# A change to a kernel

A Trainium2 kernel in raw Bass. Each change is traced through the code before it is run; then its result is given, and at the end why.

## The inputs

From the reference program:

~~~python
D_MODEL = 1024
BATCH = 1
SEQ = 512
DEPTH = 2
EXPAND = 2
D_INNER = EXPAND * D_MODEL
N_MEM = 256
EPS = 1e-6
NEG = -1e30
BIG = 1e30
POOL_WINDOWS = (2, 4, 8, 16)
POOL_WIDTH = 3 * D_INNER // 8
POOL_GROUP = POOL_WIDTH // len(POOL_WINDOWS)
RET_HEADS = 4
RET_DK = 128
RET_DV = 192
RET_CHUNK = 128
ROPE_BASE = 10000.0
MEM_HEADS = 4
MEM_DH = 128
MEM_WIDTH = MEM_HEADS * MEM_DH
NSA_HEADS = 12
NSA_KV = 2
NSA_HPG = NSA_HEADS // NSA_KV
NSA_DH = 128
CMP_BLOCK = 32
CMP_STRIDE = 16
CMP_HIDDEN = 256
SLC_BLOCK = 64
SLC_TOPK = 8
WINDOW = 512
NSA_QBLOCK = 32
REL_BUCKETS = 32
REL_MAX_DIST = 128
EVEN_SPLITS = (POOL_WIDTH, RET_HEADS * RET_DK, RET_HEADS * RET_DK, RET_HEADS * RET_DV, MEM_WIDTH, D_INNER)
ODD_SPLITS = (NSA_HEADS * NSA_DH,) + (NSA_KV * NSA_DH,) * 6 + (3 * NSA_HEADS, MEM_WIDTH, D_INNER)
EVEN_COLS = sum(EVEN_SPLITS)
ODD_COLS = sum(ODD_SPLITS)
DEPTH_2 = 1
FOURIER_WIDTH = D_MODEL // 2
FOURIER_GROUPS = 4
SSM_WIDTH = D_MODEL // 2
SSM_GROUP_CH = 16
def setup_inputs(seed=0):
    out = dict(first_inputs(seed))
    for name, value in second_inputs(seed + 1).items():
        if name != "x":
            out[name + "_2"] = value
    return out
def setup_inputs(seed=0):
    import zlib
    import numpy as np
    out = dict(_drawn_inputs(seed))
    spreads = {}
    factors = {'mem_norm_g': 5.456,
     'od_cmp_pe': 2.803,
     'od_cmp_b1': 46.024,
     'mix_norm_g_2': 2.912,
     'ssm_A_re_2': 64.0,
     'router_group_b_2': 15.666,
     'router_expert_b_2': 20.141,
     'final_norm_g_2': 8.107,
     'ssm_B_re_2': 2.764,
     'ssm_B_im_2': 2.688,
     'ssm_C_re_2': 2.878,
     'ssm_C_im_2': 2.97,
     'ffn_norm_g_2': 4.013}
    for name, (base, spread) in spreads.items():
        noise = np.random.default_rng([zlib.crc32(name.encode()), seed]).standard_normal(out[name].shape)
        drawn = base * np.exp(spread * noise) if base else spread * noise
        out[name] = __import__('jax').numpy.asarray(drawn.astype(out[name].dtype))
    for name, factor in factors.items():
        out[name] = (out[name] * factor).astype(out[name].dtype)
    return out
~~~

## The kernel

This version passes the check below. Parts that the changes do not touch are left out, as marked.

~~~python
from contextlib import ExitStack, contextmanager
import numpy as np
import concourse.bass as bass
from concourse import mybir
ALU = mybir.AluOpType
ACT = mybir.ActivationFunctionType
AX_X = mybir.AxisListType.X
F32 = mybir.dt.float32
F32R = mybir.dt.float32r
I32 = mybir.dt.int32
U32 = mybir.dt.uint32
P = 128
S = 512
NT = S // P
D = 1024
KD = D // P
EPS = 1e-6
BIG = 1e30
POOL_W, N_WIN = 768, 4
WINDOWS = (2, 4, 8, 16)
PG = POOL_W // N_WIN
PH = PG // 2
RH, RDK, RDV = 4, 128, 192
MH, MDH, N_MEM = 4, 128, 256
# ... lines 25 to 27 left out
NH, NKV, DH = 12, 2, 128
# ... lines 29 to 34 left out
GP = SG // 2
# ... lines 36 to 49 left out
U0 = Y0 + 8192
Z0 = U0 + 8192
# ... lines 52 to 55 left out
def shape_constants():
# ... lines 57 to 70 left out
    band = []
# ... lines 72 to 102 left out
def view(k, off, *shape):
    n = int(np.prod(shape))
    ap = [t[:, off - lo:off - lo + n] for lo, hi, t in k.mem if lo <= off and off + n <= hi][0]
    if len(shape) == 2:
        return ap.rearrange("p (a b) -> p a b", a=shape[0])
    if len(shape) == 3:
        return ap.rearrange("p (a b c) -> p a b c", a=shape[0], b=shape[1])
    if len(shape) == 4:
        return ap.rearrange("p (a b c d) -> p a b c d", a=shape[0], b=shape[1], c=shape[2])
    return ap
# ... lines 113 to 126 left out
        self.sem, self.n = sem, 0
    def inc(self, ins, by=1):
# ... lines 129 to 156 left out
        self.ps = ctx.enter_context(nc.psum_tensor("ps", [P, 8, 512], F32))
# ... lines 158 to 167 left out
        self.misc = C0 + 256
    def lasting_sem(self, name):
        return self.ctx.enter_context(self.nc.semaphore(name))
    def sem(self, name):
        s = self.nc.alloc_semaphore(name)
        self.phase_sems.append(s)
        return s
# ... lines 175 to 190 left out
    def link(self, eng, ins, which=None):
        c = which or self.dve_step
        c.inc(ins)
        eng.wait_ge(c.sem, c.n)
# ... lines 195 to 227 left out
        use = PHASES.index(k.chunks[n][0])
# ... lines 229 to 243 left out
        self.i, self.n, self.what, self.col, self.width, self.turned, self.t = i, n, what, col, width, turned, t
        self.last, self.done, self.evac, self.place = last, done, evac, place
        self.bank = i % 8
# ... lines 247 to 249 left out
    for c, (what, lo, n, turned) in enumerate(table):
# ... lines 251 to 293 left out
        self.what, self.col, self.width, self.turned, self.t = what, col, width, turned, t
        self.evac, self.place, self.bank = evac, place, 4 * (block % 2) + t
class SplitProjection:
    def __init__(self, k, name, table, src, on_act=(), after=None):
        self.k, self.after = k, after
# ... lines 299 to 303 left out
        for n, (what, lo, w, turned) in enumerate(self.table):
# ... lines 305 to 325 left out
    def sync(self, sp, begun=0):
# ... lines 327 to 332 left out
    def scalar_split(self, act, n):
        if n < len(self.table):
            act.wait_ge(self.loaded[n % 2], 16 * (n // 2 + 1))
            if n >= 2:
                act.wait_ge(self.group_done, self.upto[n - 2])
            elif self.after:
                act.wait_ge(self.after.group_done, self.after.upto[n - 2])
            act.copy(self.part(n, 0), self.raw(n)).then_inc(self.high, 1)
    def vector_split(self, dve, n):
        if n < len(self.table):
            dve.wait_ge(self.high, n + 1)
            dve.tensor_tensor(self.part(n, 1), self.raw(n), self.part(n, 0).bitcast(F32),
                              ALU.subtract).then_inc(self.low, 1)
# ... lines 346 to 378 left out
class Norm:
    def __init__(self, k, name, src, T, uT=None, gT=None, scratch=None, stat=0, prior=None, dst=None):
# ... lines 381 to 384 left out
        self.sd = k.stat[:, stat + 2 * T:stat + 3 * T]
        self.rs = k.stat[:, stat + 3 * T:stat + 4 * T]
        self.squared, self.mean, self.root = k.sem(name + "_squared"), k.sem(name + "_mean"), k.sem(name + "_root")
        self.normed, self.turned, self.ready = k.sem(name + "_normed"), k.sem(name + "_turned"), k.sem(name + "_uT")
        self.low = k.sem(name + "_low_ready")
        self.prior = prior
    def scalar_sums(self, act, loaded=None):
        for m in range(self.T):
# ... lines 393 to 396 left out
            ins = act.activation(self.scratch, self.src[:, m, :], ACT.Square, accum_out=self.ss[:, m:m + 1])
            ins.then_inc(self.squared, 1)
    def vector_mean(self, dve):
        dve.wait_ge(self.squared, self.T)
        dve.tensor_scalar(self.ms, self.ss, 1.0 / D, EPS, ALU.mult, ALU.add).then_inc(self.mean, 1)
    def scalar_root(self, act):
        act.wait_ge(self.mean, 1)
        act.activation(self.sd, self.ms, ACT.Sqrt).then_inc(self.root, 1)
    def vector_scale(self, dve):
        dve.wait_ge(self.root, 1)
        self.k.link(dve, dve.reciprocal(self.rs, self.sd))
        for m in range(self.T):
            dve.tensor_scalar(self.dst[:, m, :], self.src[:, m, :], self.rs[:, m:m + 1], None,
                              ALU.mult).then_inc(self.normed, 1)
    def tensor_turn(self, pe, normed=None):
        if normed is None:
            pe.wait_ge(self.normed, self.T)
# ... lines 414 to 424 left out
    def scalar_high(self, act):
        for kk in range(KD):
            act.wait_ge(self.turned, kk + 1)
            act.activation(self.k.u_parts[:, 0, kk, :], self.k.ps[:, kk, :], ACT.Copy,
                           scale=self.gT[:, kk:kk + 1]).then_inc(self.ready, 1)
    def vector_low(self, dve):
        for kk in range(KD):
            dve.wait_ge(self.ready, kk + 1)
            dve.scalar_tensor_tensor(out=self.k.u_parts[:, 1, kk, :], in0=self.k.ps[:, kk, :],
                                     scalar=self.gT[:, kk:kk + 1], in1=self.k.u_parts[:, 0, kk, :].bitcast(F32),
                                     op0=ALU.mult, op1=ALU.subtract).then_inc(self.low, 1)
    def scalar_out(self, act):
        for kk in range(KD):
            act.wait_ge(self.turned, (kk | 1) + 1)
            act.activation(self.uT[:, kk, :], self.turned_to(kk), ACT.Copy,
                           scale=self.gT[:, kk:kk + 1]).then_inc(self.ready, 1)
class TileNorm:
# ... lines 442 to 445 left out
        self.normed = [view(k, Y0 + 2048 * i + 1024, D) for i in range(2)]
        self.gains = [view(k, Y0 + 2048 * (2 + i) + 1024, D) for i in range(len(gains))]
        self.ss, self.sd, self.rs = ([k.stat[:, 12 * i + 4 * j:12 * i + 4 * j + 4] for i in range(2)] for j in range(3))
# ... lines 449 to 453 left out
    def sync(self, sp):
        for g, row in zip(self.gains, self.rows):
            sp.dma_start(g, row.to_broadcast([P, D])).then_inc(self.g_in, 16)
# ... lines 457 to 470 left out
    def scalar_high(self, act, t):
        for j in range(2):
            act.wait_ge(self.turned, 2 * t + j + 1)
            act.copy(self.k.u_parts[:, 0, 4 * j:4 * j + 4, t * P:(t + 1) * P], self.bank(t, j)).then_inc(self.high, 1)
# ... lines 475 to 515 left out
    def vector_low(self, dve, t):
        for j in range(2):
            dve.wait_ge(self.high, 2 * t + j + 1)
            dst = [self.k.u_parts[:, i, 4 * j:4 * j + 4, t * P:(t + 1) * P] for i in range(2)]
            dve.tensor_tensor(dst[1], self.bank(t, j), dst[0].bitcast(F32), ALU.subtract).then_inc(self.low, 1)
# ... lines 521 to 600 left out
def mem_in(k):
# ... lines 602 to 607 left out
    k.mv = [view(k, Z0 + 10240, MT, 512), view(k, Z0 + 12288, MT, 512)]
    const_loaded, ident_loaded, gain_loaded = (k.sem(n) for n in ("const_loaded", "ident_loaded", "gain_loaded"))
    pp = Prep(k)
    table, hot, tab = view(k, Y0 + 2048, NH), view(k, Y0 + 2064, 2048), view(k, Y0 + 4112, 2048)
# ... lines 612 to 618 left out
    with k.block() as block:
        @block.sync
        def _(sp):
# ... lines 622 to 648 left out
            sp.dma_start(k.bias_dram, tab[0:NH, :]).then_inc(k.bias_stored, 16)
            sp.wait_ge(pp.e_ok, 1)
            sp.dma_start(k.e_dram, view(k, Z0 + 1024, 4096)).then_inc(pp.stored, 16)
            sp.wait_ge(pp.c_out, 4)
            sp.dma_start(k.ct_dram, view(k, U0, 1024)).then_inc(pp.stored, 16)
            sp.wait_ge(pp.kept, 1)
            sp.dma_start(k.keep_dram, view(k, PREP, 2208)).then_inc(pp.stored, 16)
            sp.wait_ge(const_loaded, 16)
            sp.wait_ge(pp.stored, 48)
# ... lines 658 to 691 left out
        def _(act):
# ... lines 693 to 698 left out
            for c in range(2):
                act.wait_ge(t_done, c + 1)
                act.activation(tab[0:NH, 1024 * c:1024 * c + 1024].rearrange("p (c n) -> p c n", c=2),
                               k.ps[0:NH, 4 + 2 * c:6 + 2 * c, :], ACT.Copy, scale=-1.0).then_inc(t_out, 1)
# ... lines 703 to 709 left out
            for g in kv.groups:
                if g.evac == "act":
                    kv.wait_group(act, g)
                    dst = k.mv[g.what == "mv_o"]
                    act.activation(dst[:, g.t, :], k.ps[:, g.bank, :], ACT.Copy).then_inc(kv.emptied["act"], 1)
        @block.vector
        def _(dve):
# ... lines 717 to 725 left out
            def take_read_out():
                for i in range(4):
                    dve.wait_ge(pp.c_T, i + 1)
                    by_half = k.ps[:, (7, 0, 1, 2)[i], :].rearrange("p (q a c) -> p q a c", a=2, c=SC)
                    for a in range(2):
                        half = slice(SN * a, SN * (a + 1))
                        ins = dve.tensor_scalar(pp.CT[half, i // 2, GP * (i % 2):GP * (i % 2 + 1), :], by_half[half, :, a, :],
                                                (1.0, -1.0)[i // 2], None, ALU.mult)
                    ins.then_inc(pp.c_out, 1)
            dve.memset(table[NBUCKET:NBUCKET + 1, :], -BIG).then_inc(masked, 1)
            mine = [g for g in kv.groups if g.evac == "dve"]
            r = {n: pp.prm[:, i, :] for i, n in enumerate(
# ... lines 738 to 751 left out
            ts(r["n"], r["n"], ROUND, None, ALU.subtract)
# ... lines 753 to 760 left out
            k.link(dve, dve.reciprocal(r["inv"], r["inv"]))
# ... lines 762 to 774 left out
            tt(r["c_im"], r["c_im"], r["t"], ALU.subtract)
# ... lines 776 to 812 left out
def even_in(k):
    nc, d = k.nc, k.d
    x_nat = view(k, H0, NT, D)
    za = view(k, H0, NT, POOL_W)
    rq, rk = view(k, Z0, NT, 512), view(k, Z0 + 2048, NT, 512)
    rv = view(k, Z0 + 4096, NT, RH * RDV)
    k.xqT = view(k, Z0 + 7168, MH, S)
    rot = view(k, Z0 + 14336, 4, NT, 64)
    tmp = view(k, Z0 + 15360, RH, 64)
# ... lines 822 to 832 left out
    with k.block() as block:
        @block.gpsimd
        def _(pool):
            for dr in range(2):
                for h in range(2):
                    q = slice(GP * dr + 8 * h, GP * dr + 8 * h + 8)
# ... lines 839 to 868 left out
        def _(act):
            turn.scalar_high(act)
            pr.scalar_split(act, 0)
            for g in pr.groups:
                if g.t == 0:
                    pr.scalar_split(act, g.n + 1)
                if g.t == 0 and g.part and 1 <= g.block <= 4:
                    s, bank = g.block - 1, 4 * ((g.block + 1) % 2)
                    for i in range(4):
# ... lines 878 to 880 left out
                        act.copy(W1[i // 2][:, i % 2, :], k.ps[:, bank + i, :]).then_inc(w_out, 1)
# ... lines 882 to 891 left out
        def _(dve):
            turn.vector_low(dve)
            pr.vector_split(dve, 0)
            dve.wait_ge(rot_loaded, 16)
            for g in pr.groups:
                if g.t == 0:
                    pr.vector_split(dve, g.n + 1)
# ... lines 899 to 902 left out
                if g.what in ("rq", "rk"):
                    dve.wait_ge(pr.emptied["dve"], g.place - 1)
                    tab = 0 if g.what == "rq" else 2
                    heads = g.width // RDK
                    cos, sin = (spread(rot[:, tab + i, g.t, :], 1, heads) for i in range(2))
# ... lines 908 to 912 left out
                    k.link(dve, dve.tensor_tensor(o[:, :, 0:64], o[:, :, 0:64], tmp, ALU.subtract))
                    dve.tensor_tensor(o[:, :, 64:128], x[:, :, 0:64], sin, ALU.mult)
                    k.link(dve, dve.tensor_tensor(tmp, x[:, :, 64:128], cos, ALU.mult))
                    ins = dve.tensor_tensor(o[:, :, 64:128], o[:, :, 64:128], tmp, ALU.add)
                elif g.what == "xq":
                    ins = dve.tensor_scalar(k.xqT[:, g.col // P + g.t, :], bank, -(MDH ** -0.5), None, ALU.mult)
                else:
                    dst = za if g.what == "za" else rv
                    ins = dve.tensor_copy(dst[:, g.t, g.col:g.col + g.width], bank)
                ins.then_inc(pr.emptied["dve"], 1)
class MemAttention:
    def __init__(self, k, name, layer, xqT, scratch, stat):
        self.k, self.mk, self.mv, self.xqT = k, k.mk[layer], k.mv[layer], xqT
# ... lines 926 to 929 left out
        self.scored, self.low, self.exped, self.turned, self.copied, self.mixed, self.stored = (
            k.sem(f"{name}_{n}") for n in ("scored", "low", "exped", "turned", "copied", "mixed", "stored"))
        self.steps = [(h, t) for h in range(MH) for t in range(NT)]
    def tensor(self, pe, guest=None):
        k, n = self.k, len(self.steps)
        for u in range(n + 3):
            if guest:
                guest(u)
            if u < n:
# ... lines 939 to 941 left out
                pe.matmul(k.ps[:, u % 2, 0:N_MEM], self.xqT[:, h, t * P:(t + 1) * P], self.mk[:, h, :],
                          start=True, stop=True).then_inc(self.scored, 1)
            if 2 <= u < n + 2:
                v = u - 2
                pe.wait_ge(self.exped, v + 1)
                if v >= 2:
                    pe.wait_ge(self.copied, v - 1)
# ... lines 949 to 952 left out
            if u >= 3:
                v = u - 3
                h = self.steps[v][0]
                pe.wait_ge(self.copied, v + 1)
                if v >= 2:
                    pe.wait_ge(self.stored, v - 1)
                for m in range(MT):
                    mm = pe.matmul(k.ps[:, 4 + v % 2, 0:MDH], self.pT[:, v % 2, m, :],
                                   self.mv[:, m, h * MDH:(h + 1) * MDH], start=m == 0, stop=m == MT - 1)
                mm.then_inc(self.mixed, 1)
    def scalar(self, act, guest=None):
        for u in range(len(self.steps) + 3):
# ... lines 965 to 971 left out
            if u >= 4:
                act.wait_ge(self.stored, u - 3)
            act.activation(self.p[:, u % 3, :], self.k.ps[:, u % 2, 0:N_MEM], ACT.Exp, scale=-1.0,
                           bias=self.st[:, u % 4, 0:1], accum_out=self.st[:, u % 4, 1:2]).then_inc(self.exped, 1)
    def vector(self, dve, guest=None):
        k, n = self.k, len(self.steps)
        for u in range(n + 3):
            if guest:
                guest(u)
            if u < n:
                dve.wait_ge(self.scored, u + 1)
                if u >= 2:
                    dve.wait_ge(self.exped, u - 1)
                dve.tensor_reduce(self.st[:, u % 4, 0:1], k.ps[:, u % 2, 0:N_MEM], AX_X, ALU.min).then_inc(self.low, 1)
            if 2 <= u < n + 2:
                v = u - 2
                dve.wait_ge(self.turned, v + 1)
                if v >= 2:
                    dve.wait_ge(self.mixed, v - 1)
                dve.tensor_copy(self.pT[:, v % 2, :, :], k.ps[:, 2 + v % 2, 0:N_MEM]
                                .rearrange("p (m q) -> p m q", m=MT)).then_inc(self.copied, 1)
            if u >= 3:
                v = u - 3
                h, t = self.steps[v]
                dve.wait_ge(self.mixed, v + 1)
                k.link(dve, dve.reciprocal(self.st[:, v % 4, 2:3], self.st[:, v % 4, 1:2]))
                ys = self.y[:, t, 1536 + h * MDH:1536 + (h + 1) * MDH]
                dve.scalar_tensor_tensor(out=ys, in0=k.ps[:, 4 + v % 2, 0:MDH], scalar=self.st[:, v % 4, 2:3],
                                         in1=ys, op0=ALU.mult, op1=ALU.mult).then_inc(self.stored, 1)
def even_mix(k):
    nc, d = k.nc, k.d
    za = view(k, H0, NT, POOL_W)
    rq, rk = view(k, Z0, NT, 512), view(k, Z0 + 2048, NT, 512)
    rv = view(k, Z0 + 4096, NT, RH * RDV)
    rqT, rkT = view(k, U0, RH, S), view(k, U0 + 2048, RH, S)
    decay = view(k, U0 + 4096, RH, S)
    att = view(k, Z0, 2, NT, S)
    pooled = [view(k, U0 + 7168, 2, S), view(k, H0 + 3072, 2, S)]
# ... lines 1010 to 1034 stand in the diff
        @block.tensor
        def _(pe):
            for i in range(2 * RH):
                src = rq if i % 2 == 0 else rk
# ... lines 1039 to 1155 stand in the diff
    PA, PD = view(k, PREP, 2, 2 * GP, L + 1), view(k, PREP + 576, 2, 2 * GP, L + 1)
    CT = view(k, PREP + 1152, 2, 2 * GP, SC)
    tmpV = view(k, PREP + 2176, GP // 4, L + 1, SC)
    V = view(k, V0, 2 * 2, GP, (L + 1) * SC)
    pool.dma_start(view(k, PREP, 1152), k.keep_dram[:, 0:1152]).then_inc(loaded, 16)
    pool.dma_start(view(k, PREP + 1152, 1024), k.ct_dram).then_inc(loaded, 16)
    pool.wait_ge(loaded, 32)
    for dr in range(2):
        pw = (PA, PD)[dr]
        for q4 in range(4):
            q = slice(GP * dr + 4 * q4, GP * dr + 4 * q4 + 4)
            o_re, o_im = (V[:, 2 * dr + ri, 4 * q4:4 * q4 + 4, :].rearrange("p q (s c) -> p q s c", c=SC)
                          for ri in range(2))
            a_re, a_im = (spread(pw[:, ri, q, :], 3, SC) for ri in range(2))
            c_re, c_mi = (spread(CT[:, ri, q, :], 2, L + 1) for ri in range(2))
            pool.tensor_tensor(o_re, a_re, c_re, ALU.mult)
            k.link(pool, pool.tensor_tensor(tmpV, a_im, c_mi, ALU.mult), step)
            k.link(pool, pool.tensor_tensor(o_re, o_re, tmpV, ALU.add), step)
            pool.tensor_tensor(o_im, a_re, c_mi, ALU.mult)
            k.link(pool, pool.tensor_tensor(tmpV, a_im, c_re, ALU.mult), step)
            k.link(pool, pool.tensor_tensor(o_im, o_im, tmpV, ALU.subtract), step)
def out_projection(k, name, h_dram, spill, gains, loaded_ahead, split_ahead, table=False):
    nc = k.nc
    y = view(k, Y0, NT, D_IN)
    parts = (k.u_parts, k.u_parts2)
    h = view(k, H0, NT, D)
    turned, high, low, loaded, added, spilled = (
        k.sem(f"{name}_{n}") for n in ("turned", "y_high", "y_low", "h_loaded", "added", "spilled"))
    pr = k.out_pr
    tail = TileNorm(k, name + "_norm", gains, added, pr)
    k.tail, k.h_spilled = tail, spilled
    tab_in, tab_step = k.sem(name + "_table_loaded"), Counter(k.sem(name + "_table_step"))
    def turned_bank(kk):
        return 4 + kk % 4
    if table:
        k.next_pr = SplitProjection(k, "mix", MIX_IN, k.d["w_in_2"][0], ("gate",), after=pr)
    else:
        k.next_pr = SplitProjection(k, "odd", ODD_IN, k.d["od_w_in"][0], ("gate", "vwgl"), after=pr)
    with k.block() as block:
# ... lines 1195 to 1234 left out
        def _(act):
            for n in range(KI // HALF):
                if n >= split_ahead:
                    pr.scalar_split(act, n)
                for kk in range(HALF * n, HALF * (n + 1)):
                    act.wait_ge(turned, kk + 1)
                    act.copy(parts[kk // KD][:, 0, kk % KD, :], k.ps[:, turned_bank(kk), :]).then_inc(high, 1)
# ... lines 1242 to 1244 left out
            act.activation(tail.sd[0][:, 0:1], tail.eps, ACT.Sqrt, scale=1.0, bias=tail.eps)
# ... lines 1246 to 1248 left out
        def _(dve):
            for n in range(KI // HALF):
                if n >= split_ahead:
                    pr.vector_split(dve, n)
                for kk in range(HALF * n, HALF * (n + 1)):
                    dve.wait_ge(high, kk + 1)
                    dve.tensor_tensor(parts[kk // KD][:, 1, kk % KD, :], k.ps[:, turned_bank(kk), :],
                                      parts[kk // KD][:, 0, kk % KD, :].bitcast(F32), ALU.subtract).then_inc(low, 1)
            dve.wait_ge(loaded, 16)
            dve.memset(tail.eps, EPS).then_inc(tail.eps_set, 1)
# ... lines 1259 to 1262 left out
            for g in pr.groups[:-NT]:
                if g.t == 0 and g.n + 1 >= KI // HALF:
                    pr.vector_split(dve, g.n + 1)
                if g.ends:
                    add(g)
            tail.vector(dve, lambda t: add(pr.groups[t - NT]), lambda: k.next_pr.vector_split(dve, 0))
def odd_in(k):
# ... lines 1270 to 1282 left out
    raw, w2 = view(k, k.misc, CMP_HID), view(k, k.misc + 256, 2, 2, DH)
    b1, hid = view(k, k.misc + 768, 2, 2), view(k, k.misc + 772, 2, 2, NKV * NCMP)
# ... lines 1285 to 1287 left out
    cmp_small, w1_in, sum_mm, sum_out, hid_T, hid_out, k_done, k_out = (
        k.sem("cmp_" + n) for n in ("small", "weights_loaded", "summed", "sum_added", "hidden_turned", "silu", "second",
                                    "copied"))
# ... lines 1291 to 1294 left out
    tokens = [slice(64 * kv, 64 * kv + WIDE) for kv in range(2)]
    with k.block() as block:
# ... lines 1297 to 1367 left out
        def _(act):
            for g in pr.groups:
# ... lines 1370 to 1386 left out
                if g.what == "vwgl":
                    act.copy(k.vw[:, g.t, :], bank[:, 0:256])
                    ins = act.activation(k.gsig[:, g.t, :], bank[:, 256:292], ACT.Sigmoid)
                else:
                    ins = act.activation(y[:, g.t, g.col:g.col + g.width], bank, ACT.Silu)
                ins.then_inc(pr.emptied["act"], 1)
        @block.vector
        def _(dve):
            for g in pr.groups:
                if g.t == 0:
                    pr.vector_split(dve, g.n + 1)
# ... lines 1398 to 1402 left out
                if g.t == 0 and g.part and FIRST <= g.block < TURN:
                    r, bank = g.block - FIRST, 4 * ((g.block + 1) % 2)
                    dve.wait_ge(sum_mm, r + 1)
                    for kv in range(2):
                        s = k.ps[tokens[kv], bank, 0:CMP_HID]
                        if r:
                            dve.wait_ge(sum_out, r)
                            ins = dve.tensor_tensor(raw[tokens[kv]], raw[tokens[kv]], s, ALU.add)
                        else:
                            ins = dve.tensor_copy(raw[tokens[kv]], s)
                    ins.then_inc(sum_out, 1)
# ... lines 1414 to 1427 left out
                if g.what == "q":
                    ins = dve.tensor_scalar(k.qT[:, g.col // P + g.t, :], bank, -(DH ** -0.5), None, ALU.mult)
                elif g.what == "xq":
                    ins = dve.tensor_scalar(k.xqT[:, g.col // P + g.t, :], bank, -(MDH ** -0.5), None, ALU.mult)
                elif g.what == "kcvc":
                    for half in range(2):
                        dst = k.kc2[:, g.t // NKV, half, g.t % NKV, :].rearrange("p (j l) -> p j l", l=16)
                        ins = dve.tensor_tensor(dst, bank.rearrange("p (j l) -> p j l", l=16),
                                                spread(k.posT[:, g.t // NKV, half, :], 1, S // 16), ALU.add)
                elif g.turned:
                    ins = dve.tensor_copy({"ks": k.ksT, "kw": k.kwT}[g.what][:, g.t, :], bank)
                else:
                    ins = dve.tensor_copy(k.vs[:, g.t, :], bank)
                ins.then_inc(pr.emptied["dve"], 1)
def nsa(k):
# ... lines 1443 to 1451 left out
    bias_n = view(k, U0, 2, 512)
    pc = view(k, U0 + 1024, NT, NH, 32)
    sc = [view(k, o, 2, 512) for o in (U0 + 2560, U0 + 3584, H0)]
    pT = [view(k, U0 + 4608 + 1024 * i, 1024) for i in range(2)]
    acc = view(k, U0 + 6864, 2, P)
    st = view(k, H0 + 1024, 4, 4, 2)
    c_low, c_sum, c_inv = (view(k, U0 + 7136 + 48 * i, NT, NH) for i in range(3))
    y = view(k, Y0, NT, D_IN)
    ma = MemAttention(k, "mem_o", 1, k.xqT, k.misc, k.misc + 1536)
    steps = [(h, t) for h in range(NH) for t in range(NT)]
    n = len(steps)
    bc, c_cleared, c_scored, c_biased, c_shifted, c_exped, c_ready, c_used, c_copied, c_blocks = (
        k.sem("cmp_att_" + x) for x in ("bias_loaded", "cleared", "scored", "biased", "shifted", "exped", "ready",
                                        "bank_filled", "bank_copied", "blocks_loaded"))
    scored, low, exped, turned, cop_a, cop_v, mixed, stored = (
        k.sem("nsa_" + x) for x in ("scored", "low", "exped", "turned", "copied_act", "copied_dve", "mixed", "stored"))
    bias_loaded = [k.sem(f"nsa_bias{i}") for i in range(2)]
    c_uses = [("score", t) for t in range(NT)]
    for at in ("turn", 0), ("turn", 1), ("mix", 0), ("turn", 2), ("mix", 1), ("turn", 3), ("mix", 2), ("mix", 3):
        c_uses += [at] if at[0] == "turn" else [("mix", at[1], q) for q in range(N_QUADS)]
    c_at = {("score", 0): 0, ("score", 1): 1, ("score", 2): 5, ("score", 3): 6, ("turn", 0): 8, ("turn", 1): 9,
            ("mix", 0): 11, ("turn", 2): 12, ("mix", 1): 13, ("turn", 3): 14, ("mix", 2): 16, ("mix", 3): 18}
# ... lines 1474 to 1477 left out
    with k.block() as block:
# ... lines 1479 to 1501 left out
        def _(pe):
# ... lines 1503 to 1537 left out
            for u in range(n + 3):
                if u < n:
# ... lines 1540 to 1543 left out
                    if u == 1:
                        pe.wait_ge(ma.copied, len(ma.steps))
                    if u >= 2:
                        pe.wait_ge(low, 2 * (u - 1))
                    for i, kT in enumerate((k.ksT, k.kwT)):
                        pe.matmul(k.ps[:, 2 * (u % 2) + i, 0:m], k.qT[:, h, t * P:(t + 1) * P], kT[:, g, 0:m],
                                  start=True, stop=True).then_inc(scored, 1)
                if u >= 3:
# ... lines 1552 to 1558 left out
                    if v >= 2:
                        pe.wait_ge(stored, v - 1)
# ... lines 1561 to 1566 left out
                    mm.then_inc(mixed, 1)
                if 2 <= u < n + 2:
                    v = u - 2
                    h, t = steps[v]
                    if v == 0:
                        pe.wait_ge(ma.stored, len(ma.steps))
# ... lines 1573 to 1581 left out
        def _(act):
            def guest(u):
                if 5 <= u < 5 + NT:
                    t = u - 5
                    act.wait_ge(c_shifted, t + 1)
                    act.activation(pc[:, t, :, 0:NCMP], pc[:, t, :, 0:NCMP], ACT.Exp, scale=-1.0).then_inc(c_exped, 1)
                for use, at in c_at.items():
# ... lines 1589 to 1591 left out
                    if use[0] == "turn":
                        act.wait_ge(c_used, c_number(use))
                        act.copy(pcT[:, t, :], k.ps[:, c_bank(use), 0:N_QUADS * P]).then_inc(c_copied, 1)
                    elif use[0] == "mix":
                        for q in range(N_QUADS):
                            act.wait_ge(c_used, c_number(("mix", t, q)))
                            act.copy(y_cmp[:, t, QUAD * DH * q:QUAD * DH * (q + 1)],
                                     k.ps[:, c_bank(("mix", t, q)), :]).then_inc(c_copied, 1)
            ma.scalar(act, guest)
            for u in range(n + 2):
                if u < n:
                    w = (steps[u][1] + 1) * P
                    for b in range(2):
                        act.wait_ge(low, 2 * u + b + 1)
                        if u >= 4 and b == 0:
                            act.wait_ge(stored, u - 3)
# ... lines 1608 to 1610 left out
                if u >= 2:
# ... lines 1612 to 1614 left out
                    if v >= 2:
                        act.wait_ge(mixed, v - 1)
                    act.copy(pT[v % 2][:, 0:w], k.ps[:, 4, 0:w]).then_inc(cop_a, 1)
        @block.vector
        def _(dve):
            def shift(t):
# ... lines 1621 to 1629 left out
                dve.tensor_tensor(x, x, spread(c_low[:, t, :], 2, NCMP), ALU.subtract).then_inc(c_shifted, 1)
            def scale(t):
# ... lines 1632 to 1646 left out
            for u in range(n + 3):
                if u < n:
# ... lines 1649 to 1652 left out
                    for b in range(2):
                        dve.wait_ge(scored, 2 * u + b + 1)
# ... lines 1655 to 1659 left out
                if 2 <= u < n + 2:
                    v = u - 2
                    w = (steps[v][1] + 1) * P
                    if v >= 2:
                        dve.wait_ge(mixed, v - 1)
                    dve.wait_ge(turned, 2 * v + 2)
                    dve.tensor_copy(pT[v % 2][:, 512:512 + w], k.ps[:, 5, 0:w]).then_inc(cop_v, 1)
                if u >= 3:
# ... lines 1668 to 1675 left out
                    dve.wait_ge(mixed, v + 1)
                    o = k.ps[:, 6 + v % 2, :]
                    ys = y[:, t, h * DH:(h + 1) * DH]
# ... lines 1679 to 1683 left out
                    dve.tensor_tensor(ys, ys, a, ALU.mult).then_inc(stored, 1)
def mix_in(k):
# ... lines 1686 to 1694 left out
    small, skips, k_mm, kk_ok, kk_st, u_in = (
        k.sem("lag_" + n) for n in ("tables_loaded", "skips", "done", "copied", "stored", "u_loaded"))
    tail, pr = k.tail, k.next_pr
    x_stored, us_stored = (k.sem("mix_" + n) for n in ("x_stored", "us_stored"))
    with k.block() as block:
# ... lines 1700 to 1703 left out
        def _(pool):
# ... lines 1705 to 1717 left out
            for b in range(4):
                pool.wait_ge(kk_ok, b + 1)
                pool.dma_start(k.kk_dram[:, 1920 * b:1920 * (b + 1)], view(k, k.misc, 1920)[0:SC]).then_inc(kk_st, 16)
# ... lines 1721 to 1778 left out
def ssm(k):
# ... lines 1780 to 1813 left out
    with k.block() as block:
# ... lines 1815 to 1820 left out
        def _(sp):
            sp.dma_start(view(k, U0, 4096), k.w1_dram[:, 0:4096]).then_inc(w_in[0], 16)
            sp.dma_start(dk, k.keep_dram[:, 2176:2208]).then_inc(dk_in, 16)
            sp.dma_start(view(k, U0 + 4096, 4096), k.w1_dram[:, 4096:8192]).then_inc(w_in[1], 16)
# ... lines 1825 to 1893 left out
        def _(act):
            for b in range(4):
                act.wait_ge(u_T, b + 1)
                act.copy(Uc[:, 8 * b:8 * b + 8, :], k.ps[:, b, :].rearrange("p (g c) -> p g c", g=8)).then_inc(u_out, 1)
# ... lines 1898 to 1902 left out
            for g in range(FG):
                act.wait_ge(ft_mm, g + 1)
                act.copy(CS[:, g, :], k.ps[:, g, :]).then_inc(cs_a, 1)
        def last_sums(act):
            for b in range(4):
                act.wait_ge(y_mm, b + 1)
                act.copy(y_bank(b, 0), y_sum(b, 0)).then_inc(y_a, 1)
# ... lines 1910 to 1969 left out
def mix_mid(k):
    nc, d = k.nc, k.d
    ys, gyT = view(k, H0, NT, 512), view(k, H0 + 2048, 4, S)
# ... lines 1973 to 2144 left out
    sem, _ = part_sem(k, n)
# ... lines 2146 to 2155 left out
    sem, count = part_sem(k, n)
    eng.wait_ge(sem, 16 * count)
def mix_out(k):
# ... lines 2159 to 2177 left out
    before = view(k, R0 + 744, P)
# ... lines 2179 to 2188 left out
    ss, sd, rs, eps = (k.stat[:, 4 * i:4 * i + 4] for i in range(4))
# ... lines 2190 to 2203 left out
    with k.block() as block:
# ... lines 2205 to 2353 left out
        def _(dve):
# ... lines 2355 to 2368 left out
            def norm(m):
                dve.wait_ge(rooted, m + 1)
                k.link(dve, dve.reciprocal(rs[:, m:m + 1], sd[:, m:m + 1]))
                dve.scalar_tensor_tensor(out=hn[:, m, :, :].rearrange("p k c -> p c k"),
                                         in0=h[:, m, :].rearrange("p (c k) -> p c k", k=KD), scalar=rs[:, m:m + 1],
                                         in1=gain.rearrange("p (c k) -> p c k", k=KD), op0=ALU.mult, op1=ALU.mult
                                         ).then_inc(gained, 1)
# ... lines 2376 to 2449 left out
class Route:
# ... lines 2451 to 2466 left out
    def weights(self, dve):
# ... lines 2468 to 2492 left out
STORES = 2
def moe(k):
    nc, ps = k.nc, k.ps
# ... lines 2496 to 2507 left out
    stored = [k.sem(f"moe_stored{i}") for i in range(STORES)]
# ... lines 2509 to 2743 left out
        k, ps, table, prod, ids, base, upto = self.k, self.k.ps, self.table, self.prod, self.ids, self.base, self.upto
# ... lines 2745 to 2785 left out
        k, ps, homes, xT, aT, yT = self.k, self.k.ps, self.homes, self.xT, self.aT, self.yT
# ... lines 2787 to 2822 left out
        k, ps, yn = self.k, self.k.ps, self.yn
# ... lines 2824 to 2843 left out
class Finish:
# ... lines 2845 to 2850 left out
        self.ss, self.sd, self.rs, self.eps, self.dummy = s[:, 0:4], s[:, 4:8], s[:, 8:12], s[:, 12:13], s[:, 13:14]
# ... lines 2852 to 2890 left out
    def vector(self, dve):
        k, x3 = self.k, self.x3
        def scale(m):
# ... lines 2894 to 2919 left out
        k.ys_dram = nc.dram_tensor("ys", (S, 512), F32, kind="Internal").ap()
# ... lines 2921 to 2964 left out
~~~

## The check

Each version is built for the chip and then run in the instruction-level simulator with its race detector on. The run must end, and the outputs must be finite and agree with the reference within bounds. A version can fail by a data race, a semaphore race, a deadlock, NaN or inf, wrong values, a read of memory that it has not written, or a refusal by the build. The simulator fills memory that was never written with NaN and refuses most reads of bytes that still belong to an earlier tile. The race detector takes semaphore waits and drains, with what follows from them, as order. Queue order serves between TensorE's matmuls and transposes, except in the row-tile case below; on another engine it does not order a compute instruction's write after an earlier compute instruction's read, whatever the distance. It also counts as data races, when nothing orders them, two engines on one PSUM bank and 32-partition quadrant, reads included; two matmuls from different row tiles of one tiling mode into one bank and quadrant; and two Pool instructions in which different Q7 cores both read or both write the same 16 partitions, the cores being counted from each operand's start partition. A wait on an engine's compute instruction covers its earlier compute instructions. Most reads of SBUF or PSUM bytes last written under another tensor's name are refused, padding included.

## Change 1, to the kernel above

~~~diff
--- before.py
+++ after.py
@@ -1010,25 +1010,30 @@
     band = view(k, Z0 + 13312, N_WIN * 3, P)
     pool_w = view(k, Z0 + 14848, N_WIN, 2, PG)
     pscale = view(k, Z0 + 16384, POOL_W)
-    ln = view(k, k.misc + 1024, 2, RDV)
     bn = view(k, k.misc + 1408, 2, NT, 6)
     mv = view(k, k.misc + 1456, 2, NT, 2)
     sd = view(k, k.misc + 1472, 2, NT, 3)
     ptmp = view(k, U0 + 6144, 2, PG)
     y = view(k, Y0, NT, D_IN)
     ma = MemAttention(k, "mem_e", 0, k.xqT, k.misc, k.misc + 1536)
-    tab, turned, copied_a, copied_v, scored, decayed, mixed, ln_in, ln_root, ln_out = (
-        k.sem("ret_" + n) for n in ("tables", "turned", "copied_act", "copied_dve", "scored", "decayed", "mixed",
-                                    "moments", "root", "normed"))
-    pool_in, pooled_by, pool_mm, pool_out = (k.sem("pool_" + n) for n in ("banded", "copied", "mixed", "stored"))
+    decay_in, turned, copied_a, copied_v, scored, decayed, mixed, ln_in, ln_root, ln_taken, ln_inverse = (
+        k.sem("ret_" + n) for n in ("decay", "turned", "copied_act", "copied_dve", "scored", "decayed", "mixed",
+                                    "moments", "root", "centred", "inverse"))
+    band_in, pool_w_in, pscale_in, pool_in, pooled_by, pool_mm, pool_out = (
+        k.sem("pool_" + n) for n in ("band", "weights", "scale", "banded", "copied", "mixed", "stored"))
+    score_at = [k.ps[:, 0, :], k.ps[:, 1, 0:384], k.ps[:, 2, 0:256], k.ps[:, 1, 384:512]]
+    score_order = (1, 3, 0, 2)
+    halves = [(b, (t % 2) * RDV) for b in (0, 1) for t in range(2)]
+    mix_at = [k.ps[:, 4 + b, o:o + RDV] for b, o in halves]
+    pool_at = [k.ps[:, 6 + b, o:o + PG] for b, o in halves]
     k.out_pr = ahead = SplitProjection(k, "even_out", column_blocks(("h", 0, D, 512, False)), d["ev_w_out"][0])
     with k.block() as block:
         @block.sync
         def _(sp):
-            sp.dma_start(view(k, U0 + 4096, 2048), d["decay"]).then_inc(tab, 16)
-            sp.dma_start(view(k, Z0 + 13312, 1536), d["band"]).then_inc(tab, 16)
-            sp.dma_start(pool_w[0:PH], d["ev_pool_w"][0].rearrange("g (h c) n -> c g h n", h=2)).then_inc(tab, 16)
-            sp.dma_start(pscale, d["ev_pool_scale"].to_broadcast([P, POOL_W])).then_inc(tab, 16)
+            sp.dma_start(view(k, U0 + 4096, 2048), d["decay"]).then_inc(decay_in, 16)
+            sp.dma_start(view(k, Z0 + 13312, 1536), d["band"]).then_inc(band_in, 16)
+            sp.dma_start(pool_w[0:PH], d["ev_pool_w"][0].rearrange("g (h c) n -> c g h n", h=2)).then_inc(pool_w_in, 16)
+            sp.dma_start(pscale, d["ev_pool_scale"].to_broadcast([P, POOL_W])).then_inc(pscale_in, 16)
             load_weights(k, sp, "even_mix")
             for n in range(2):
                 ahead.begin(sp, n)
@@ -1039,117 +1044,135 @@
                 for m in range(NT):
                     t = pe.transpose(k.ps[:, i, m * P:(m + 1) * P], src[:, m, (i // 2) * P:(i // 2 + 1) * P], k.ident)
                 t.then_inc(turned, 1)
-            pe.wait_ge(copied_a, RH)
-            pe.wait_ge(copied_v, RH)
-            for h in range(RH + 1):
-                if h < RH:
-                    for kt in range(NT):
-                        if h:
-                            pe.wait_ge(decayed, NT * (h - 1) + kt + 1)
-                        pe.matmul(k.ps[:, kt, kt * P:S], rkT[:, h, kt * P:(kt + 1) * P], rqT[:, h, kt * P:S],
-                                  start=True, stop=True).then_inc(scored, 1)
-                if h:
-                    g = h - 1
-                    pe.wait_ge(decayed, NT * (g + 1))
-                    if g >= 2:
-                        pe.wait_ge(ln_out, g - 1)
-                    for t in range(NT):
-                        bank = 4 + 2 * (g % 2) + t // 2
-                        o = (t % 2) * RDV
-                        for kt in range(t + 1):
-                            mm = pe.matmul(k.ps[:, bank, o:o + RDV], att[:, g % 2, kt, t * P:(t + 1) * P],
-                                           rv[:, kt, g * RDV:(g + 1) * RDV], start=kt == 0, stop=kt == t)
-                    mm.then_inc(mixed, 1)
-            pe.wait_ge(ln_out, RH)
-            pe.wait_ge(tab, 16 * 4)
-            for g in range(N_WIN):
-                for c in range(2):
-                    i = 2 * g + c
-                    if i >= 2:
-                        pe.wait_ge(pooled_by, i - 1)
-                    for t in range(NT):
-                        o = k.ps[0:PH, i % 2, t * P:(t + 1) * P]
-                        ch = slice(i * PH, (i + 1) * PH)
-                        if t:
-                            pe.matmul(o, za[:, t - 1, ch], band[:, 3 * g + 2, :], start=True, stop=False)
-                        mm = pe.matmul(o, za[:, t, ch], band[:, 3 * g + (t > 0), :], start=t == 0, stop=True)
-                    mm.then_inc(pool_in, 1)
+            def score(h):
+                if h == 0:
+                    pe.wait_ge(copied_a, 2)
+                    pe.wait_ge(copied_v, 1)
+                for i, kt in enumerate(score_order):
+                    if h:
+                        pe.wait_ge(decayed, NT * (h - 1) + max(i + 1, 2))
+                    pe.matmul(score_at[kt], rkT[:, h, kt * P:(kt + 1) * P], rqT[:, h, kt * P:S],
+                              start=True, stop=True).then_inc(scored, 1)
+            def mix(h):
+                pe.wait_ge(decayed, NT * (h + 1))
+                if h == 0:
+                    pe.wait_ge(copied_a, RH)
+                    pe.wait_ge(copied_v, RH)
+                else:
+                    pe.wait_ge(ln_taken, h)
                 for t in range(NT):
-                    u = NT * g + t
-                    pe.wait_ge(pooled_by, 2 * g + 2)
-                    if u >= 4:
-                        pe.wait_ge(pool_out, u - 3)
+                    for kt in range(t + 1):
+                        mm = pe.matmul(mix_at[t], att[:, h % 2, kt, t * P:(t + 1) * P],
+                                       rv[:, kt, h * RDV:(h + 1) * RDV], start=kt == 0, stop=kt == t)
+                mm.then_inc(mixed, 1)
+            def pool_band(i):
+                if i == 0:
+                    pe.wait_ge(band_in, 16)
+                    pe.wait_ge(copied_v, 2)
+                else:
+                    pe.wait_ge(pooled_by, i)
+                for t in range(NT):
+                    o = k.ps[0:PH, 3, t * P:(t + 1) * P]
+                    ch = slice(i * PH, (i + 1) * PH)
+                    if t:
+                        pe.matmul(o, za[:, t - 1, ch], band[:, 3 * (i // 2) + 2, :], start=True, stop=False)
+                    mm = pe.matmul(o, za[:, t, ch], band[:, 3 * (i // 2) + (t > 0), :], start=t == 0, stop=True)
+                mm.then_inc(pool_in, 1)
+            def pool_mix(g):
+                if g == 0:
+                    pe.wait_ge(pool_w_in, 16)
+                pe.wait_ge(pooled_by, 2 * g + 2)
+                for t in range(NT):
+                    if g:
+                        pe.wait_ge(pool_out, NT * (g - 1) + 2 * (t // 2) + 2)
                     for c in range(2):
-                        mm = pe.matmul(k.ps[:, 2 + u % 4, 0:PG], pooled[g % 2][0:PH, c, t * P:(t + 1) * P],
-                                       pool_w[0:PH, g, c, :], start=c == 0, stop=c == 1)
+                        mm = pe.matmul(pool_at[t], pooled[g % 2][0:PH, c, t * P:(t + 1) * P], pool_w[0:PH, g, c, :],
+                                       start=c == 0, stop=c == 1)
                     mm.then_inc(pool_mm, 1)
-            pe.wait_ge(pool_out, N_WIN * NT)
+            score(0)
+            for h in range(RH):
+                pool_band(2 * h)
+                mix(h)
+                pool_band(2 * h + 1)
+                if h < RH - 1:
+                    score(h + 1)
+                pool_mix(h)
+            pe.wait_ge(ln_taken, RH)
             ma.tensor(pe)
         @block.scalar
         def _(act):
             for h in range(RH):
                 act.wait_ge(turned, 2 * h + 1)
                 act.copy(rqT[:, h, :], k.ps[:, 2 * h, :]).then_inc(copied_a, 1)
-            for h in range(RH):
-                act.wait_ge(ln_in, h + 1)
-                act.activation(sd[:, h % 2, :, 1], sd[:, h % 2, :, 0], ACT.Sqrt).then_inc(ln_root, 1)
-                if 1 <= h <= 2:
-                    ahead.scalar_split(act, h - 1)
-            for i in range(2 * N_WIN):
+            def take_band(i):
                 act.wait_ge(pool_in, i + 1)
                 if i >= 4:
                     act.wait_ge(pool_mm, NT * (i // 2 - 1))
-                act.copy(pooled[(i // 2) % 2][0:PH, i % 2, :], k.ps[0:PH, i % 2, :]).then_inc(pooled_by, 1)
+                act.copy(pooled[(i // 2) % 2][0:PH, i % 2, :], k.ps[0:PH, 3, :]).then_inc(pooled_by, 1)
+            for h in range(RH):
+                take_band(2 * h)
+                take_band(2 * h + 1)
+                act.wait_ge(ln_in, h + 1)
+                act.activation(sd[:, h % 2, :, 1], sd[:, h % 2, :, 0], ACT.Sqrt).then_inc(ln_root, 1)
+                act.wait_ge(ln_taken, h + 1)
+                act.wait_ge(ln_inverse, h + 1)
+                for t in range(NT):
+                    ys = y[:, t, POOL_W + h * RDV:POOL_W + (h + 1) * RDV]
+                    act.activation(ys, ys, ACT.Copy, scale=sd[:, h % 2, t, 2:3])
+                if h < 2:
+                    ahead.scalar_split(act, h)
             ma.scalar(act)
         @block.vector
         def _(dve):
             for h in range(RH):
                 dve.wait_ge(turned, 2 * h + 2)
                 dve.tensor_copy(rkT[:, h, :], k.ps[:, 2 * h + 1, :]).then_inc(copied_v, 1)
-            dve.wait_ge(tab, 16 * 4)
-            dve.wait_ge(turned, 2 * RH)
-            for h in range(RH + 1):
-                if h < RH:
-                    for kt in range(NT):
-                        dve.wait_ge(scored, NT * h + kt + 1)
-                        if h >= 2 and kt == 0:
-                            dve.wait_ge(mixed, h - 1)
-                        dve.tensor_tensor(att[:, h % 2, kt, kt * P:S], k.ps[:, kt, kt * P:S],
-                                          decay[:, h, 0:S - kt * P], ALU.mult).then_inc(decayed, 1)
-                if h:
-                    g = h - 1
-                    dve.wait_ge(mixed, h)
-                    o = [k.ps[:, 4 + 2 * (g % 2) + t // 2, (t % 2) * RDV:(t % 2 + 1) * RDV] for t in range(NT)]
-                    for t in range(NT):
-                        ins = dve.bn_stats(bn[:, g % 2, t, :], o[t])
-                    k.link(dve, ins)
-                    for t in range(NT):
-                        ins = dve.bn_aggr(mv[:, g % 2, t, :], bn[:, g % 2, t, :])
-                    k.link(dve, ins)
-                    dve.tensor_scalar(sd[:, g % 2, :, 0], mv[:, g % 2, :, 1], EPS, None, ALU.add).then_inc(ln_in, 1)
-                    dve.wait_ge(ln_root, g + 1)
-                    k.link(dve, dve.reciprocal(sd[:, g % 2, :, 2], sd[:, g % 2, :, 1]))
-                    for t in range(NT):
-                        ys = y[:, t, POOL_W + g * RDV:POOL_W + (g + 1) * RDV]
-                        k.link(dve, dve.tensor_scalar(ln[:, t % 2, :], o[t], mv[:, g % 2, t, 0:1],
-                                                      sd[:, g % 2, t, 2:3], ALU.subtract, ALU.mult))
-                        ins = dve.tensor_tensor(ys, ys, ln[:, t % 2, :], ALU.mult)
-                        if t < NT - 1:
-                            k.link(dve, ins)
-                    ins.then_inc(ln_out, 1)
-                    dve.wait_ge(ln_out, g + 1)
-            for g in range(N_WIN):
+            def decay_by(h):
+                if h == 0:
+                    dve.wait_ge(decay_in, 16)
+                    dve.wait_ge(turned, 2 * RH)
+                if h >= 2:
+                    dve.wait_ge(mixed, h - 1)
+                for i, kt in enumerate(score_order):
+                    dve.wait_ge(scored, NT * h + max(i + 1, 2))
+                    dve.tensor_tensor(att[:, h % 2, kt, kt * P:S], score_at[kt], decay[:, h, 0:S - kt * P], ALU.mult
+                                      ).then_inc(decayed, 1)
+            def norm(h):
+                dve.wait_ge(mixed, h + 1)
+                for t in range(NT):
+                    ins = dve.bn_stats(bn[:, h % 2, t, :], mix_at[t])
+                k.link(dve, ins)
+                for t in range(NT):
+                    ins = dve.bn_aggr(mv[:, h % 2, t, :], bn[:, h % 2, t, :])
+                k.link(dve, ins)
+                dve.tensor_scalar(sd[:, h % 2, :, 0], mv[:, h % 2, :, 1], EPS, None, ALU.add).then_inc(ln_in, 1)
+                for t in range(NT):
+                    ys = y[:, t, POOL_W + h * RDV:POOL_W + (h + 1) * RDV]
+                    ins = dve.scalar_tensor_tensor(out=ys, in0=mix_at[t], scalar=mv[:, h % 2, t, 0:1], in1=ys,
+                                                   op0=ALU.subtract, op1=ALU.mult)
+                ins.then_inc(ln_taken, 1)
+                dve.wait_ge(ln_root, h + 1)
+                dve.reciprocal(sd[:, h % 2, :, 2], sd[:, h % 2, :, 1]).then_inc(ln_inverse, 1)
+            def pool_gate(g):
+                if g == 0:
+                    dve.wait_ge(pscale_in, 16)
                 for t in range(NT):
                     u = NT * g + t
-                    dve.wait_ge(pool_mm, u + 1)
+                    dve.wait_ge(pool_mm, 2 * (u // 2) + 2)
                     if u >= 2:
                         dve.wait_ge(pool_out, u - 1)
                     ys = y[:, t, g * PG:(g + 1) * PG]
-                    k.link(dve, dve.tensor_tensor(ptmp[:, u % 2, :], k.ps[:, 2 + u % 4, 0:PG],
-                                                  pscale[:, g * PG:(g + 1) * PG], ALU.mult))
+                    k.link(dve, dve.tensor_tensor(ptmp[:, u % 2, :], pool_at[t], pscale[:, g * PG:(g + 1) * PG],
+                                                  ALU.mult))
                     dve.tensor_tensor(ys, ys, ptmp[:, u % 2, :], ALU.mult).then_inc(pool_out, 1)
-                if 1 <= g <= 2:
-                    ahead.vector_split(dve, g - 1)
+            decay_by(0)
+            for h in range(RH):
+                norm(h)
+                if h < RH - 1:
+                    decay_by(h + 1)
+                pool_gate(h)
+                if h < 2:
+                    ahead.vector_split(dve, h)
             ma.vector(dve)
 V0 = Z0 + 8192
 def read_out_table(k, pool, loaded, step):
~~~

### Trace

**Step 1. The hunks in order.**
- Setup: `ln` is removed. `tab` (one semaphore, four DMAs) becomes `decay_in`, `band_in`, `pool_w_in` and `pscale_in`. `ln_out` becomes `ln_taken` and `ln_inverse`. New PSUM views: `score_at` (bank 0; bank 1 cols 0:384 and 384:512; bank 2 cols 0:256), `mix_at` (banks 4, 5 at 0 and 192), `pool_at` (banks 6, 7 at 0 and 192).
- Sync: each table DMA increments its own semaphore.
- Tensor: retention and pooling interleave per head; the bands use bank 3 alone.
- Scalar: `take_band`, Sqrt, then a new in-place `activation(ys, ys, Copy, scale=sd[...,2:3])`; splits 0 and 1 follow heads 0 and 1.
- Vector: `decay_by`, `norm`, `pool_gate`, `vector_split` interleave; centring and gating are fused.

**Step 2. Do the first PE writes hit banks still being evacuated?** Transposes fill banks 0 to 7; ACT empties 0, 2, 4, 6 and DVE empties 1, 3, 5, 7. `score(0)` writes 0, 1, 2 after `copied_a` 2 (banks 0, 2) and `copied_v` 1 (bank 1). `pool_band(0)` takes bank 3 after `copied_v` 2. `mix(0)` waits for both counts at 4, freeing 4 to 7; `pool_mix(0)` follows it. All covered.

**Step 3. Bank 1 holds two score blocks. Can DVE read it while PE writes it?** The order is kt 1, 3, 0, 2. DVE waits `scored >= 4h + max(i+1, 2)`: for h=0 that is 2, 2, 3, 4, so both bank 1 matmuls are finished before the first read. Going back, `score(1)` waits for `decayed` 2, 2, 3, 4, and `mix(0)` has already waited for 4. For h=3, DVE waits for 14, 14, 15, 16 and PE for 10, 10, 11, 12. Each block is one matmul with start=True, so clearing bank 1's bits harms nothing. The widths 512, 384, 256 and 128 match `S - kt*P`.

**Step 4. `att` covers Z0..Z0+4096, where `rq` and `rk` lie.** `decay_by(0)` waits `turned >= 8`, so every transpose has read its source. Reuse of a slot at h=2 waits `mixed >= 1`, and at h=3 `mixed >= 2`: the last reader is done. `mix(h)` waits `decayed >= 4(h+1)`.

**Step 5. Banks 4 and 5, now single-buffered.** `mixed` rises once, after all four t. `norm(h)` waits `mixed >= h+1`, so no PE write overlaps a DVE read. `mix(1)` waits `ln_taken >= 1`, which sits on the last `scalar_tensor_tensor`, behind every `bn_stats`; `mix(3)` waits for 3. The groups in one bank run one after another, each complete before the next start=True clears the bits. The Trainium skill's PSUM page describes that clearing as of bits, not data, so finished columns survive.

**Step 6. Bank 3.** `pool_band(i)` waits `pooled_by >= i`, and ACT copies after `pool_in >= i+1`. `pooled` slot reuse: i=4 and 5 wait `pool_mm >= 4`, i=6 and 7 wait for 8; these are the slot's last readers, g=0 and g=1. The slots lie at U0+7168..8192 and H0+3072..4096, beside `decay` (ends U0+6144), `ptmp` (ends U0+6528) and `za` (ends H0+3072). Earlier use overwrites nothing live.

**Step 7. Banks 6 and 7.** `pool_gate` waits `pool_mm >= 2*(u//2)+2`: u=0,1 → 2; u=2,3 → 4; u=14,15 → 16. DVE reads a bank only once both of its halves are written. `pool_mix(1)` waits `pool_out` 2, 2, 4, 4; g=3 waits 10, 10, 12, 12. Each pair of reads is done before its bank is rewritten. `ptmp[u%2]` is rewritten after `pool_out >= u-1`, which counts op u-2.

**Step 8. Statistics on DVE. Is `mv` overwritten at h+2 with the old read unordered?** The `scalar_tensor_tensor` of h reads `mv[:, h%2]` with no `link` after it. However, `norm(h+1)` waits `mixed >= h+2`, and PE's `mix(h+1)` waited `ln_taken >= h+1`. That chain covers the read before `bn_aggr` of h+2. `bn` is covered by the link after `bn_aggr`. The reads of `mv` by `tensor_scalar` and the fused op follow that same link.

**Step 9. `sd` shared between ACT and DVE.** Sqrt(h) waits `ln_in`; the reciprocal waits `ln_root`; ACT's scaling waits `ln_inverse >= h+1`. At h+2 DVE writes column 0 after `ln_root >= h+2` from `norm(h+1)`. Sqrt(h+1) comes after the scales of h on ACT, and a wait on it covers them. The Sqrt at h+2 rewrites column 1 after ACT waited `ln_inverse >= h+1`. No open pair.

**Step 10. The in-place ACT scale, the newest access.** DVE writes `ys` = (o − mean)·y, and ACT waits `ln_taken >= h+1` before reading it. DVE touches those columns (768 + 192h) for no other head; `pool_gate` stays in 0:768 and memory attention in 1536 on. A `[P,1]` SBUF scale is a legal ACTIVATE operand. The fused op has one PSUM tensor, one SBUF tensor and an SBUF pointer scalar, within the one-PSUM-input rule. The product equals the old one apart from rounding. No increment follows these scales, but ACT's later `exped` increments stand behind them, and the next use of `y` is in another block. The body of `k.block` is left out.

**Step 11. Can the engines wait in a ring?** Head 0: PE does score(0), band 0, then mix(0) after DVE's decay_by(0). Band 1 needs ACT's band 0 copy. Then score(1) needs only `decayed` 4, and pool_mix(0) needs `pooled_by` 2, which ACT gives before its `ln_in` wait. DVE's norm(0) waits `ln_root` 1; ACT gets there after `pool_in` 2, which PE gives without DVE. decay_by(1) needs `scored` 8, issued before pool_mix(0).
Head 1: band 2 needs `pooled_by` 2, and mix(1) needs `decayed` 8 and `ln_taken` 1. Band 3 needs ACT past head 0, which needs `ln_inverse` 1 and the load for split 0. pool_mix(1) needs `pool_out` 4 from pool_gate(0), which precedes norm(1). `vector_split(0)` waits `high` 1, raised at the end of ACT's head 0.
Head 3: mix(3) needs `decayed` 16 from decay_by(3), whose `scored` 16 came before pool_mix(2). take_band(6) needs `pool_mm` 8. No cycle appears.

**Step 12. Hand-over to `ma`.** It writes banks 0 to 5. Banks 0 to 2 are freed by `decayed` 16 in mix(3), bank 3 by `pooled_by` 8 in pool_mix(3), banks 4 and 5 by `pe.wait_ge(ln_taken, RH)`. The dropped `pool_out` 16 wait guarded the old pool banks 2 to 5; pooling now ends in 6 and 7, which the printed `ma` lines never use. ACT's first Exp takes its bias from `ma`'s first reduce on DVE, issued after pool_gate(3).

**Step 13. Split buffers.** `vector_split` 0 and 1 now run during retention. `part` and `raw` addresses are left out; the printed lines show no overlap with `rqT`, `rkT` or `att`. `vector_split` waits `high` n+1.

**Step 14. Tables and semaphores.** `decay`, `band`, `pool_w` and `pscale` are each awaited at 16 before first use, one DMA per semaphore. PE reads band and pool_w, DVE reads decay and pscale. Semaphores grow by four; the total is not printed.

**Step 15. Weighing.** No fault was found. The riskiest new access is ACT's in-place scaling of `ys` with the recycled `sd` slot, closed by the `ln_taken` and `ln_inverse` waits and by `ln_root` of the next head. Next are the low parts' unseen addresses. The forecast is that the version will pass.

Verdict before the run: it passes the check (chance of passing: 88 in 100).

### Result

The version passed the check.

## Why change 1 passed

A near version failed with a data race:

~~~text
PsumBankConflict: PSUM bank conflict (core 0): DVE READ(ps) and the earlier PE WRITE(ps) both use PSUM bank 1, partitions 0-31, and nothing orders them: the earlier instruction is PE instruction #1323 and engine DVE is only synchronized with PE instructions through #1321.
Prior Instruction I-2370 :  PE Matmult out=[dt.float32@ps_set+896:[[4096, 128], [1, 128]]] in=[dt.float32@mem_u_set+384:[[25600, 128], [1, 128]], dt.float32@mem_u_set+2432:[[25600, 128], [1, 128]]] start_tensor_calc=True stop_tensor_calc=True tile_size=(128, 128) tile_position=(0, 0)  update:S[ret_scored]++1
[cut]
~~~

From that version to this one:

~~~diff
--- before.py
+++ after.py
@@ -1023,4 +1023,5 @@
         k.sem("pool_" + n) for n in ("band", "weights", "scale", "banded", "copied", "mixed", "stored"))
     score_at = [k.ps[:, 0, :], k.ps[:, 1, 0:384], k.ps[:, 2, 0:256], k.ps[:, 1, 384:512]]
+    score_order = (1, 3, 0, 2)
     halves = [(b, (t % 2) * RDV) for b in (0, 1) for t in range(2)]
     mix_at = [k.ps[:, 4 + b, o:o + RDV] for b, o in halves]
@@ -1048,7 +1049,7 @@
                     pe.wait_ge(copied_a, 2)
                     pe.wait_ge(copied_v, 1)
-                for kt in range(NT):
+                for i, kt in enumerate(score_order):
                     if h:
-                        pe.wait_ge(decayed, NT * (h - 1) + kt + 1)
+                        pe.wait_ge(decayed, NT * (h - 1) + max(i + 1, 2))
                     pe.matmul(score_at[kt], rkT[:, h, kt * P:(kt + 1) * P], rqT[:, h, kt * P:S],
                               start=True, stop=True).then_inc(scored, 1)
@@ -1084,5 +1085,5 @@
                 for t in range(NT):
                     if g:
-                        pe.wait_ge(pool_out, NT * (g - 1) + t + 1)
+                        pe.wait_ge(pool_out, NT * (g - 1) + 2 * (t // 2) + 2)
                     for c in range(2):
                         mm = pe.matmul(pool_at[t], pooled[g % 2][0:PH, c, t * P:(t + 1) * P], pool_w[0:PH, g, c, :],
@@ -1133,6 +1134,6 @@
                 if h >= 2:
                     dve.wait_ge(mixed, h - 1)
-                for kt in range(NT):
-                    dve.wait_ge(scored, NT * h + kt + 1)
+                for i, kt in enumerate(score_order):
+                    dve.wait_ge(scored, NT * h + max(i + 1, 2))
                     dve.tensor_tensor(att[:, h % 2, kt, kt * P:S], score_at[kt], decay[:, h, 0:S - kt * P], ALU.mult
                                       ).then_inc(decayed, 1)
@@ -1158,5 +1159,5 @@
                 for t in range(NT):
                     u = NT * g + t
-                    dve.wait_ge(pool_mm, u + 1)
+                    dve.wait_ge(pool_mm, 2 * (u // 2) + 2)
                     if u >= 2:
                         dve.wait_ge(pool_out, u - 1)
~~~

The easiest place to break was PSUM bank 1, which now holds two score blocks: `score_at[1]` in columns 0:384 and `score_at[3]` in 384:512. The rule comes from the check and from the Trainium skill's PSUM page: two engines on one bank and quadrant must be ordered, disjoint columns included.

The passing version puts both blocks first, `score_order = (1, 3, 0, 2)`. DVE waits `scored` for `NT * h + max(i + 1, 2)`, so its first bank 1 read follows both matmuls. The later matmuls write banks 0 and 2.

In the near version PE went kt 0, 1, 2, 3 and DVE waited `NT * h + kt + 1`. The read of block 1 needed only the second matmul, while the fourth was still to write bank 1. The message fits: the write at `ps_set+896` is 512 + 384, 128 columns wide, hence `score_at[3]`. DVE was synchronised through #1321 and the writer is #1323, two instructions later. The DVE instruction is not printed; likely it is the kt = 1 read.

On the return path, `mix(h)` waits `decayed` for `NT * (h + 1)` before `score(h + 1)`, so PE cannot rewrite bank 1 under a read. That also holds without the PE `max`.

The trace in hindsight. The forecast was right. Step 3 decided it: it asked whether DVE can read bank 1 while PE writes it, and closed that with waits 2, 2, 3, 4, the place where the near version failed.

Step 11 is false in "which PE gives without DVE". `pool_in` 2 comes from `pool_band(1)`, behind `mix(0)`, which waits `decayed` 4 and `copied_v` 4; `pool_band(0)` also waits `copied_v` 2. DVE raises all of these before `norm(0)`, so there is still no ring.

Step 13 rested on left-out `part` and `raw` addresses, and step 10 on the left-out body of `k.block`. The pass settles both for the simulator; a chip was not run.

To carry over. When a change packs several matmul outputs that another engine reads into one PSUM bank, check that the first read waits for the last write into that bank and quadrant, not merely for the block being read, or that each write left until after a read waits for that read, and check the reverse order before the bank is rewritten.
